# A change to a kernel

A Trainium2 kernel in Tile. Each change is traced through the code before it is run; then its result is given, and at the end why.

## The inputs

From the reference program:

~~~python
D_MODEL = 1024
BATCH = 1
SEQ = 512
DEPTH = 1
HEAD_DIM = 64
D_MIX = D_MODEL
NSA_WIDTH = D_MIX // 2
NSA_HEADS = NSA_WIDTH // HEAD_DIM
NSA_KV_HEADS = 2
NSA_GQA = NSA_HEADS // NSA_KV_HEADS
KV_WIDTH = NSA_KV_HEADS * HEAD_DIM
CMP_BLOCK = 32
CMP_STRIDE = 16
CMP_HIDDEN = 2 * HEAD_DIM
SEL_BLOCK = 64
SEL_TOPK = 16
WINDOW = 512
Q_BLOCK = 64
N_BRANCH = 3
RWKV_WIDTH = D_MIX - NSA_WIDTH
RWKV_HEADS = RWKV_WIDTH // HEAD_DIM
DECAY_LORA = 64
AAA_LORA = 64
GATE_LORA = 128
D_FF = 4 * D_MODEL
RMS_EPS = 1e-6
GN_EPS = HEAD_DIM * 1e-5
NEG_BIG = -1e30
FORCED_SCORE = 1e6
NSA_SIZES = (NSA_WIDTH,) + (KV_WIDTH,) * 6 + (NSA_HEADS * N_BRANCH,)
RWKV_SIZES = (RWKV_WIDTH,) * 3 + (DECAY_LORA, AAA_LORA, GATE_LORA)
NSA_COLS = sum(NSA_SIZES)
RWKV_COLS = sum(RWKV_SIZES)
D_IN_PROJ = NSA_COLS + RWKV_COLS
kernel_name = 'hybrid_nsa_rwkv7_layer'
_first_inputs = setup_inputs
_narrow_inputs = setup_inputs
~~~

The reference program's inputs, by name, type and shape:

~~~text
x: float32 [1, 512, 1024]
ln_mix_g: float32 [1, 1024]
w_in: float32 [1, 1024, 3096]
nsa_gate_b: float32 [1, 24]
q_norm_g: float32 [1, 64]
kc_norm_g: float32 [1, 64]
ks_norm_g: float32 [1, 64]
kw_norm_g: float32 [1, 64]
cmp_k_pos: float32 [1, 32, 64]
cmp_k_w1: float32 [1, 2048, 128]
cmp_k_w2: float32 [1, 128, 64]
cmp_v_pos: float32 [1, 32, 64]
cmp_v_w1: float32 [1, 2048, 128]
cmp_v_w2: float32 [1, 128, 64]
rwkv_mu: float32 [1, 1792]
rwkv_w0: float32 [1, 512]
rwkv_w2: float32 [1, 64, 512]
rwkv_a0: float32 [1, 512]
rwkv_a2: float32 [1, 64, 512]
rwkv_g2: float32 [1, 128, 512]
rwkv_k_k: float32 [1, 512]
rwkv_k_a: float32 [1, 512]
rwkv_r_k: float32 [1, 8, 64]
rwkv_lnx_w: float32 [1, 512]
rwkv_lnx_b: float32 [1, 512]
w_out: float32 [1, 1024, 1024]
ln_ffn_g: float32 [1, 1024]
w_ff1: float32 [1, 1024, 4096]
w_ff2: float32 [1, 4096, 1024]
~~~

## The kernel

This version passes the check below. Parts that the changes do not touch are left out, as marked.

~~~python
import math
from contextlib import ExitStack
import numpy as np
import concourse.bass as bass
import concourse.tile as tile
from concourse import mybir
from concourse._compat import with_exitstack
F32 = mybir.dt.float32
F32R = mybir.dt.float32r
I32 = mybir.dt.int32
AF = mybir.ActivationFunctionType
ALU = mybir.AluOpType
AX = mybir.AxisListType
T = 512
URGENT = ()
PIN_AT = -1
AHEAD = 4
LF, LA, PF = 1.0, 1.0, 1.0
D = 1024
NT = 4
KD = 8
NSA = 1304
RW0 = 1304
DFF = 4096
DECAY = math.exp(-0.5)
BIG = 1e33
PLACES = {
    'wr': (2144, 2), 'wh': (2144, 3), 'wl': (2144, 3), 'n8': (8192, 4), 'c': (2048, 6),
    'zk': (2048, 4), 'zr': (2048, 4), 'zv': (2048, 4), 'e': (2080, 5),
    'ar': (2048, 4), 'uv': (2048, 4), 'ga': (2048, 2), 'yl': (2048, 4), 'qu': (2048, 1), 'lv': (2048, 1),
    'bk': (6144, 1), 'inv': (1024, 6), 'x1': (1024, 1), 'sn': (1024, 2), 'yy': (2048, 2), 'o': (2048, 1),
    'kt': (2048, 8), 'vh': (2048, 4), 'qq': (2048, 7), 'tb': (2048, 1), 'cs': (1024, 3), 'pcm': (512, 4),
}
C_ID = 0
C_GM = 128
C_TRI = 256
C_LM = 384
C_EYE = 544
C_IND = 576
C_BS = 578
C_HM = 1090
C_N1 = 1092
C_DIST = 0
C_CD = 512
C_CV = 640
C_SLQ = 641
C_SLM = 649
C_N2 = 657
def make_consts():
    c = np.zeros((128, C_N1), np.float32)
    c2 = np.zeros((128, C_N2), np.float32)
    p = np.arange(128)
# ... lines 53 to 64 left out
    c[:, C_EYE:C_EYE + 32] = s32[:, None] == t32[None]
    d = p[:, None] - np.arange(512)[None] + 384
    c2[:, C_DIST:C_DIST + 512] = np.where(d >= 0, d, BIG)
    for i in range(4):
        dc = 128 * i + p[:, None] - 16 * t32[None] - 31
        c2[:, C_CD + 32 * i:C_CD + 32 * i + 32] = np.where((dc >= 0) & (t32[None] < 31), dc, BIG)
    c2[:, C_CV] = p >= 31
    c[:, C_IND:C_IND + 2] = p[:, None] // 64 == np.arange(2)[None]
    for e in range(2):
        for sl in range(2):
            m = (p[:, None] // 64 == e) & (p[None] // 64 == sl)
            c[:, C_BS + 128 * (2 * e + sl):C_BS + 128 * (2 * e + sl) + 128] = m
    c2[:, C_SLQ:C_SLQ + 8] = 2.0 ** np.arange(1, 9)
    c2[:, C_SLM:C_SLM + 8] = 2.0 ** -np.arange(1, 9)
    return np.concatenate([c, c2], axis=1)
@with_exitstack
def layer(ctx: ExitStack, tc: tile.TileContext, A, cst, out, dbg=None):
    nc = tc.nc
    PSUM = bass.MemoryType.PSUM
    V, S, G, PE = nc.vector, nc.scalar, nc.gpsimd, nc.tensor
    def dump(name, ap):
        if dbg and name in dbg:
            nc.sync.dma_start(dbg[name], ap)
    def bc(ap, shape):
        return ap.to_broadcast(shape)
    clock = [0.0]
    done = {}
    urgent = []
    PEE = mybir.EngineType.PE
    def pin(first, k0):
        new = [i_ for i_ in nc.cur_bb.bb.instructions[k0:] if i_.engine == PEE]
        if not new:
            return
        if first:
            urgent[:] = [new[PIN_AT if PIN_AT < 0 else min(PIN_AT, len(new) - 1)]]
        elif urgent:
            for i_ in new:
                tc.add_manual_dep(i_, urgent[0].name,
                                  mybir.DependencyInfo(mybir.DependencyClass.NoSync, mybir.DependencyReason.DATA),
                                  reason="order")
    def merge(streams):
        live = [[pr, n, g_, clock[0], None] for n, (pr, g_) in enumerate(streams)]
        while live:
            for s_ in live:
                if s_[4] is not None and s_[4]():
                    s_[4] = None
                    s_[3] = max(s_[3], clock[0])
            can = [s_ for s_ in live if s_[4] is None]
            assert can, [s_[0] for s_ in live]
            ready = [s_ for s_ in can if s_[3] <= clock[0]]
            if not ready:
                clock[0] = min(s_[3] for s_ in can)
                continue
            s_ = min(ready, key=lambda z: (z[0], z[1]))
            k0 = len(nc.cur_bb.bb.instructions)
            try:
                r_ = next(s_[2])
            except StopIteration:
                r_ = None
            pin(s_[0] in URGENT, k0)
            if r_ is None:
                live.remove(s_)
                continue
            if callable(r_):
                s_[4] = r_
            else:
                clock[0] += r_[0] * (PF if s_[0] in URGENT else 1)
                s_[3] = clock[0] + r_[1] * (LF if s_[0] in URGENT else 1) + (LA if s_[0] in URGENT else 0)
    cp = ctx.enter_context(tc.tile_pool(name="cp", bufs=1))
    sm = ctx.enter_context(tc.tile_pool(name="sm", bufs=2))
    up = ctx.enter_context(tc.tile_pool(name="up", bufs=1))
    psA = ctx.enter_context(tc.tile_pool(name="psA", bufs=1, space=PSUM))
    def bank(tag, n):
        return lambda shape, name, dt=F32: psA.tile(shape, dt, name=name, tag=tag, bufs=n)
    ps, pq_, pz_, pa_, pb_ = bank("ps", 2), bank("pq", 1), bank("pz", 1), bank("pa", 2), bank("pb", 2)
    def at(place, shape, name, dt=F32):
        size, n = PLACES[place]
        assert int(np.prod(shape[1:])) * 4 <= size
        return up.tile(shape, dt, name=name, tag=place, bufs=n)
    def cycle(*places):
        k = [0]
        def f(shape, name, dt=F32):
            k[0] += 1
            return at(places[(k[0] - 1) % len(places)], shape, name, dt)
        return f
    def small(n, name):
        return sm.tile([128, n], F32, name=name, tag=name)
    X = [[at('kt', [128, 512], "x") for _ in range(2)] for _ in range(NT)]
    def load_x(i):
        for b in range(2):
            nc.sync.dma_start(X[i][b], A['x'][0, i * 128:(i + 1) * 128, b * 512:(b + 1) * 512])
    for i in range(NT):
        load_x(i)
    CT = cp.tile([128, C_N1], F32, name="CT")
    nc.scalar.dma_start(CT, cst[:, 0:C_N1])
    ident = CT[:, C_ID:C_ID + 128]
    GM = CT[:, C_GM:C_GM + 128]
    TRI = CT[:, C_TRI:C_TRI + 128]
    IND = CT[:, C_IND:C_IND + 2]
    def gain_load(src, place):
        g_ = [at(place[b], [128, 512], "gain") for b in range(2)]
        for b in range(2):
            nc.scalar.dma_start(g_[b], src[0:1, b * 512:(b + 1) * 512].partition_broadcast(128))
        return g_
    g1 = gain_load(A['ln_mix_g'], ('vh', 'vh'))
    NV = 70
    vrow = at('vh', [NV, 128], "vrow")
    o = 0
    VO = {}
    def vload(key, src, rows):
        nonlocal o
        VO[key] = o
        nc.scalar.dma_start(vrow[o:o + rows, :], src)
        o += rows
    def vload_perm(key, src):
        nonlocal o
        VO[key] = o
        for p in range(2):
            nc.scalar.dma_start(
                vrow[o + 2 * p:o + 2 * p + 2, :].rearrange("e (f d) -> e f d", f=2),
                src[p * 256:(p + 1) * 256].rearrange("(f e d) -> e f d", f=2, e=2))
        o += 4
# ... lines 187 to 200 left out
    VEC = cp.tile([128, nv], F32, name="VEC")
    V.tensor_copy(VEC, pvec)
    def vec(key, j=0, n=1):
        return VEC[:, VO[key] + j:VO[key] + j + n]
    OMU = cp.tile([128, 14], F32, name="OMU")
    V.tensor_scalar(OMU, vec('mu', 0, 14), -1.0, 1.0, op0=ALU.mult, op1=ALU.add)
    KAH = cp.tile([128, 4], F32, name="KAH")
    V.tensor_scalar(KAH, vec('ka', 0, 4), 0.5, None, op0=ALU.mult)
    KAC = cp.tile([128, 4], F32, name="KAC")
    V.tensor_scalar(KAC, vec('ka', 0, 4), -0.5, 1.0, op0=ALU.mult, op1=ALU.add)
    def rsqrt(v, n, key, p=128):
        y = small(n, "rs_y" + key)[0:p]
        t = small(n, "rs_t" + key)[0:p]
        V.tensor_scalar(y.bitcast(I32), v.bitcast(I32), 1, None, op0=ALU.logical_shift_right)
        V.tensor_scalar(y.bitcast(I32), y.bitcast(I32), -1, 0x5f3759df, op0=ALU.mult, op1=ALU.add)
        for _ in range(3):
            V.scalar_tensor_tensor(t, y, -0.5, y, op0=ALU.mult, op1=ALU.mult)
            V.tensor_tensor(t, t, v, op=ALU.mult)
            V.scalar_tensor_tensor(y, t, 1.5, y, op0=ALU.add, op1=ALU.mult)
        return y
    w_raw, w_hi, w_lo = cycle('wr'), cycle('wh'), cycle('wl')
    def split(raw, shape, hi=None, lo=None):
        hi = (hi or w_hi)(shape, "whi", F32R)
        lo = (lo or w_lo)(shape, "wlo", F32R)
        S.copy(hi, raw)
        V.tensor_tensor(lo, raw, hi.bitcast(F32), op=ALU.subtract)
        return hi, lo
    def wload(src, a, b, perm=False, hi=None, lo=None):
        raw = w_raw([128, a, b], "wraw")
        nc.sync.dma_start(raw, src)
# ... lines 231 to 240 left out
        return hi, lo
    def mm3(o_, l, r, first, last):
        PE.matmul(o_, l[0], r[0], start=first, stop=False)
        PE.matmul(o_, l[0], r[1], start=False, stop=False)
        PE.matmul(o_, l[1], r[0], start=False, stop=last)
    def norm_T(i, x_, gain, NH_, NL_, place, pool, raw=None):
        ss = small(2, "ss")
        tmp = [at(place, [128, 512], "nt") for _ in range(2)]
# ... lines 249 to 263 left out
    XH = [at('n8', [128, NT, 4, 128], "XH", F32R) for _ in range(2)]
    XL = [at('n8', [128, NT, 4, 128], "XL", F32R) for _ in range(2)]
    for i in range(NT):
        norm_T(i, X[i], g1, XH, XL, 'qq', pa_)
    def xk(k, i0=0, i1=NT):
        return XH[k // 4][:, i0:i1, k % 4, :], XL[k // 4][:, i0:i1, k % 4, :]
    def xt(k, i):
        return XH[k // 4][:, i, k % 4, :], XL[k // 4][:, i, k % 4, :]
    w_in = A['w_in'][0].rearrange("(k p) n -> p k n", p=128)
    t4 = lambda ap: ap.rearrange("p (i t) -> p i t", t=128)
    SG = at('c', [128, T], "SG")
    THA = at('c', [128, T], "THA")
    XA = at('c', [128, T], "XA")
# ... lines 277 to 279 left out
    SEL = THA[96:104, :].rearrange("p (a b) -> p a b", b=64)
    RST = XA[96:104, :].rearrange("p (i t) -> p i t", i=NT)
# ... lines 282 to 291 left out
    Z = {}
    sh_at = cycle('yy', 'yy', 'o')
    def shift_mix(pa, m, outs):
        tmp = sh_at([128, T], "sh")
        G.memset(tmp[:, 0:1], 0.0)
        S.activation(tmp[:, 1:T], pa[:, 0:T - 1], AF.Copy, scale=vec('mu', m))
        n = T // len(outs)
        for i, o_ in enumerate(outs):
            V.scalar_tensor_tensor(o_, pa[:, i * n:(i + 1) * n], OMU[:, m:m + 1], tmp[:, i * n:(i + 1) * n],
                                   op0=ALU.mult, op1=ALU.add)
    BLOCKS = [(RW0 + 6 * 256, 256, False), (RW0 + 512, 256, False), (RW0 + 768, 256, False), (RW0, 256, False),
              (RW0 + 256, 256, False), (RW0 + 1024, 256, True), (RW0 + 1280, 256, True), (512, 256, False),
              (768, 268, False), (1036, 268, False), (0, 256, False), (256, 256, False)]
    PIECES = [(c0, n, perm, h) for c0, n, perm in BLOCKS for h in range(4)]
# ... lines 306 to 308 left out
    def piece(c0, h):
        while len(ahead) < 3 and pos_[0] < len(PIECES):
            c_, n, perm, h_ = PIECES[pos_[0]]
            first = pos_[0] < 4
            ahead.append((c_, h_, wload(w_in[:, 2 * h_:2 * h_ + 2, c_:c_ + n], 2, n, perm,
                                        cycle('zv') if first else None, cycle('zr') if first else None)))
            pos_[0] += 1
        c_, h_, w_ = ahead.pop(0)
        assert (c_, h_) == (c0, h)
        return w_
    def feat_cols(c0, use, halves=False):
        turn[0] ^= 1
        pas = [(pa_, pb_)[turn[0]]([128, T], "pa") for _ in range(2)]
        W = []
# ... lines 323 to 334 left out
        for j in range(2):
            use(j, pas[j])
    def zt(kind):
        Z[kind] = [at('z' + kind, [128, 4, 128], kind) for _ in range(NT)]
    def rw_in():
        WA = at('e', [128, T], "WA")
# ... lines 341 to 345 left out
        S.activation(SG, SG, AF.Tanh, scale=0.5)
        V.tensor_scalar(SG, SG, 0.5, 0.5, op0=ALU.mult, op1=ALU.add)
        pss = ps([128, NT, 8], "pss")
        def use_k(f, pa):
            shift_mix(pa, 4 + f, [z_[:, f, :] for z_ in Z['k']])
            sq = at('e', [128, NT, 128], "sq")
            for i in range(NT):
                S.activation(sq[:, i, :], Z['k'][i][:, f, :], AF.Square, scale=vec('kk', f))
            for i in range(NT):
                PE.matmul(pss[:, i, 2 * f:2 * f + 2], sq[:, i, :], IND, start=True, stop=True)
# ... lines 356 to 371 left out
    def rw_v():
        yield lambda: 'rw_kr' in done
        zt('v')
        for b in range(2):
            yield from feat_cols(RW0 + (4 + b) * 256,
                                 lambda j, pa: shift_mix(pa, 8 + 2 * b + j, [z_[:, 2 * b + j, :] for z_ in Z['v']]))
        done['rw_in'] = 1
    cv = lambda ap, c: ap[:, :, c * 64:(c + 1) * 64]
    c8 = lambda ap: ap.rearrange("p f (c t) -> p (f c) t", c=2)
    ROW = (slice(0, 64), slice(64, 128))
    ST = {}
    state = {'S': None}
    YR = [None] * NT
    def rw_prep(i):
        yield lambda: 'rw_kr' in done and (i < 1 or ('inv', i - 1) in done) and (i < 2 or ('chain', i - 2) in done)
        st = ST[i] = {}
        tok = slice(i * 128, (i + 1) * 128)
        ZR, ZK = Z['r'][i], Z['k'][i]
# ... lines 390 to 392 left out
        S.activation(u1, pu, AF.Tanh, scale=0.5)
        V.tensor_scalar(u1, u1, 1.0, None, op0=ALU.add)
        yield 0.9, 2.6
        pc = ps([128, 4, 128], "pc")
        for f in range(4):
            PE.matmul(pc[:, f, :], u1[:, f * 128:(f + 1) * 128], TRI, start=True, stop=True)
        PP = at('e', [128, 8, 65], "PP")
        IP = at('e', [128, 8, 64], "IP")
        DC = sm.tile([128, 8], F32, name="DC", tag="DC")
        G.memset(PP[:, :, 0:1], 1.0)
        S.activation(PP[:, :, 1:65], c8(pc), AF.Exp, scale=-0.5 * DECAY)
        S.activation(IP, c8(pc), AF.Exp, scale=0.5 * DECAY)
# ... lines 405 to 409 left out
        S.activation(ta, pa, AF.Tanh, scale=0.5)
        pb = ps([128, 4, 128], "pb")
        for f in range(4):
            PE.matmul(pb[:, f, :], SEL[:, 2 * f:2 * f + 2, :].rearrange("r a b -> r (a b)"),
                      RST[:, i, :], start=True, stop=True)
        kkn = at('e', [128, 4, 128], "kkn")
        mk = at('e', [128, 4, 128], "mk")
        for f in range(4):
            V.scalar_tensor_tensor(kkn[:, f, :], ZK[:, f, :], vec('kk', f), pb[:, f, :], op0=ALU.mult, op1=ALU.mult)
            V.tensor_scalar(mk[:, f, :], ta[:, f, :], KAH[:, f:f + 1], KAC[:, f:f + 1], op0=ALU.mult, op1=ALU.add)
        G.tensor_tensor(ZK, ZK, mk, op=ALU.mult)
        AR = [at('ar', [128, 4, 2, 64], "AR") for _ in range(2)]
        BK = at('bk', [128, 8, 3, 64], "BK")
        PPc = PP.rearrange("p (f c) t -> p f c t", c=2)
        for c in range(2):
            V.scalar_tensor_tensor(AR[c][:, :, 0, :], cv(kkn, c), -1.0, PPc[:, :, c, 0:64], op0=ALU.mult, op1=ALU.mult)
            G.tensor_tensor(AR[c][:, :, 1, :], cv(ZR, c), PPc[:, :, c, 1:65], op=ALU.mult)
        ba = at('e', [128, 4, 128], "ba")
        V.scalar_tensor_tensor(ba, ta, 1.0, kkn, op0=ALU.add, op1=ALU.mult)
        V.scalar_tensor_tensor(BK[:, :, 0, :], c8(ba), 0.5, IP, op0=ALU.mult, op1=ALU.mult)
        S.copy(BK[:, :, 2, :], BK[:, :, 0, :])
        G.tensor_tensor(BK[:, :, 1, :], c8(ZK), IP, op=ALU.mult)
        yield 2.6, 1.0
        yield lambda: i < 1 or ('prep', i - 1) in done
        GA = [at('ga', [128, 8, 64], f"GA{e}") for e in range(2)]
        YL = [[at('yl', [128, 4, 2, 64], f"YL{e}") for c in range(2)] for e in range(2)]
        for c in range(2):
            for e in range(2):
                pg = ps([128, 4, 2, 64], "pg")
                for f in range(4):
                    PE.matmul(pg[:, f], BK[ROW[e], 2 * f + c, e:e + 2, :].rearrange("p a b -> p (a b)"),
                              AR[c][ROW[e], f].rearrange("p a b -> p (a b)"), start=True, stop=True)
                cs = slice(4 * c, 4 * c + 4)
                V.tensor_tensor(GA[e][:, cs, :], pg[:, :, 0, :], bc(GM[:, None, 0:64], [128, 4, 64]), op=ALU.mult)
                V.tensor_tensor(YL[e][c][:, :, 1 - e, :], pg[:, :, 1, :], bc(GM[:, None, 64:128], [128, 4, 64]),
                                op=ALU.mult)
                yield 0.9, 0.0
        for e in range(2):
            pt = ps([128, 2, 4, 64], "ptb")
            for c in range(2):
                for f in range(4):
                    PE.transpose(pt[:, c, f, :], BK[ROW[e], 2 * f + c, e:e + 2, :].rearrange("p a b -> p (a b)"),
                                 ident[ROW[e], ROW[e]])
            for c in range(2):
                S.copy(YL[e][c][:, :, e, :], pt[:, c])
        yield 1.0, 2.5
        done['inv', i] = 1
        def values():
            ZV = Z['v'][i]
            pv = ps([128, 2, 2, 128], "pv")
            for c in range(2):
                for p in range(2):
                    for e in range(2):
                        PE.matmul(pv[ROW[1 - e], c, p, :], ZV[:, 2 * p + e, c * 64:(c + 1) * 64], ident,
                                  start=True, stop=True)
            UV = [at('uv', [128, 8, 64], f"UV{e}") for e in range(2)]
            for e in range(2):
                S.copy(UV[e][ROW[1 - e]], pv[ROW[1 - e]].rearrange("p c q (f d) -> p (c q f) d", f=2))
            rkp = at('e', [128, 4, 128], "rkp")
            for f in range(4):
                V.scalar_tensor_tensor(rkp[:, f, :], ZR[:, f, :], vec('rk', f), ZK[:, f, :], op0=ALU.mult, op1=ALU.mult)
            pbn = ps([128, 4, 128], "pbn")
            for p in range(2):
                for e in range(2):
                    for sl in range(2):
                        PE.matmul(pbn[:, 2 * p + e, :], CT[:, C_BS + 128 * (2 * e + sl):C_BS + 128 * (2 * e + sl) + 128],
                                  rkp[:, 2 * p + sl, :], start=sl == 0, stop=sl == 1)
            V.tensor_tensor(ZV, pbn, ZV, op=ALU.mult)
            st.update(UV=UV, ZV=ZV)
        if i:
            values()
            yield 3.0, 0.0
        QL = at('inv', [128, 8, 32], "QL")
# ... lines 483 to 486 left out
        def qm(l):
            t_ = at('inv', [128, 8, 32], "qm")
            (G if l else V).tensor_tensor(t_, QL, bc(CT[:, None, C_LM + 32 * l:C_LM + 32 * l + 32], [128, 8, 32]), op=ALU.mult)
            return t_
        Q = at('inv', [128, 8, 32], "Q")
        V.tensor_tensor(Q, qm(0), bc(CT[:, None, C_EYE:C_EYE + 32], [128, 8, 32]), op=ALU.add)
        def tr(q):
            t_ = at('inv', [128, 8, 32], "Tn")
            V.transpose(t_.rearrange("p a b -> p (a b)"), q.rearrange("p a b -> p (a b)"))
            return t_
        Tm = tr(Q)
        def mm32(o_, l, r):
            for b_ in range(8):
                for g in range(4):
                    rows = slice(32 * g, 32 * g + 32)
                    PE.matmul(o_[rows, b_, :], l[rows, b_, :], r[rows, b_, :], start=True, stop=True)
        for l in range(1, 5):
# ... lines 504 to 513 left out
            Q = tr(Tm)
# ... lines 515 to 531 left out
        QU = at('qu', [128, 8, 64], "QU")
# ... lines 533 to 541 left out
        UV = st['UV']
# ... lines 543 to 546 left out
        LV = at('lv', [128, 8, 64], "LV")
        S.copy(LV, pl)
        st.update(DC=DC, AR=AR, YL=YL, QU=QU, LV=LV)
        yield 0.9, 1.2
        done['prep', i] = 1
    def rw_chain(q):
        i, c = divmod(q, 2)
        st = ST[i]
        cs = slice(4 * c, 4 * c + 4)
        S_ = state['S']
        AR, UV, YL, QU, LV, DC = (st[k] for k in ('AR', 'UV', 'YL', 'QU', 'LV', 'DC'))
        if c == 0:
            st['YY'] = at('yy', [128, 8, 64], "YY")
        YY = st['YY']
        if q:
            pp = pq_([128, 4, 64], "pp")
            for f in range(4):
                for e in range(2):
                    PE.matmul(pp[ROW[e], f, :], AR[c][ROW[e], f, 0, :], S_[ROW[e], f, :], start=True, stop=True)
            yield 0.7, 0.8
            X1 = at('x1', [128, 4, 64], "X1")
            V.tensor_tensor(X1, pp, LV[:, cs, :], op=ALU.add)
        else:
            X1 = LV[:, cs, :]
        pu = pq_([128, 4, 64], "puu")
        for f in range(4):
            for e in range(2):
                PE.matmul(pu[ROW[e], f, :], QU[ROW[e], 4 * c + f, :], X1[ROW[e], f, :], start=True, stop=True)
        S.copy(UV[0][ROW[0], cs, :], pu[ROW[0]])
        V.tensor_copy(UV[1][ROW[1], cs, :], pu[ROW[1]])
        yield 0.7, 0.8
        py = pq_([128, 2, 4, 64], "py")
        for f in range(4):
            for e in range(2):
                uv = UV[e][:, 4 * c + f, :]
                if q:
                    PE.matmul(py[ROW[1 - e], e, f, :], AR[c][ROW[e], f, 1, :], S_[ROW[e], f, :],
                              start=True, stop=False)
                PE.matmul(py[ROW[1 - e], e, f, :], YL[e][c][:, f, 1 - e, :], uv, start=not q, stop=True)
                PE.matmul(py[ROW[e], e, f, :], YL[e][c][:, f, e, :], uv, start=True, stop=True)
        if q < 7:
            Sn = at('sn', [128, 4, 64], "Sn")
            dec = DC[:, c::2].unsqueeze(2)
            for e in range(2):
                if q:
                    V.tensor_tensor(Sn[ROW[e]], py[ROW[e], e], S_[ROW[e]], op=ALU.add)
                else:
                    V.tensor_copy(Sn[ROW[e]], py[ROW[e], e])
            V.tensor_tensor(Sn, Sn, bc(dec, [128, 4, 64]), op=ALU.mult)
            state['S'] = Sn
        for e in range(2):
            S.copy(YY[ROW[1 - e], cs, :], py[ROW[1 - e], e])
        yield 1.8, 1.5
    def rw_out(i):
        st = ST[i]
        YY = st['YY']
        mean = small(8, "mean")
        V.tensor_reduce(mean, YY, axis=AX.X, op=ALU.add)
        V.tensor_scalar(mean, mean, 1.0 / 64, None, op0=ALU.mult)
        V.tensor_tensor(YY, YY, bc(mean.unsqueeze(2), [128, 8, 64]), op=ALU.subtract)
# ... lines 607 to 609 left out
        V.tensor_reduce(var, sq, axis=AX.X, op=ALU.add)
        V.tensor_scalar(var, var, 1.0 / 64, 64e-5, op0=ALU.mult, op1=ALU.add)
        rs = rsqrt(var, 8, 'o')
        V.tensor_tensor(YY, YY, bc(rs.unsqueeze(2), [128, 8, 64]), op=ALU.mult)
        yield 0.0, 5.0
        pt = ps([128, 2, 2, 2, 64], "pty")
# ... lines 616 to 626 left out
        for kt in range(4):
            PE.matmul(pgt[:, kt, :], G2P[:, kt, :], SG[:, i * 128:(i + 1) * 128], start=True, stop=True)
        YR[i] = at('zk', [128, 4, 128], "YR")
        V.tensor_tensor(YR[i], Y1, pgt, op=ALU.mult)
# ... lines 631 to 633 left out
    def rw_scan():
        for i in range(NT):
            yield lambda: ('prep', i) in done
            yield from rw_chain(2 * i)
            yield from rw_chain(2 * i + 1)
            done['chain', i] = 1
    def rw_outs():
        for i in range(NT):
            yield lambda: ('chain', i) in done
            yield from rw_out(i)
    CT2 = cp.tile([128, C_N2], F32, name="CT2")
    nc.scalar.dma_start(CT2, cst[:, C_N1:C_N1 + C_N2])
    identr = cp.tile([128, 128], F32R, name="identr")
    DIST = CT2[:, C_DIST:C_DIST + 512]
    GK = cp.tile([128, 3, 64], F32, name="GK")
    GB = cp.tile([128, 24], F32, name="GB")
    GT = cp.tile([128, NT, 24], F32, name="GT")
    KCT = cp.tile([128, 2, 32], F32, name="KCT")
    VCM = cp.tile([128, 2, 4, 64], F32, name="VCM")
    W2C = cp.tile([128, 2, 64], F32, name="W2C")
    KT, VH, QT = {}, {}, {}
    YN = [None] * NT
    def nsa_consts():
        gq = at('cs', [128, 4, 64], "gq")
        for j, nm in enumerate(('q_norm_g', 'ks_norm_g', 'kw_norm_g', 'kc_norm_g')):
            nc.scalar.dma_start(gq[:, j, :], A[nm][0:1, :].partition_broadcast(128))
        for j in range(3):
            V.scalar_tensor_tensor(GK[:, j, :], gq[:, 0, :], -0.125, gq[:, 1 + j, :], op0=ALU.mult, op1=ALU.mult)
        nc.scalar.dma_start(GB, A['nsa_gate_b'][0:1, :].partition_broadcast(128))
        V.tensor_copy(identr, ident)
    def tok_cols(c0, n, use):
        pas = [(pa_ if i < 2 else pb_)([128, 512], "pa") for i in range(NT)]
        for h in range(4):
            hi, lo = piece(c0, h)
            for kk in range(2):
                k = 2 * h + kk
                for i in range(NT):
                    mm3(pas[i][:, 0:n], xt(k, i), (hi[:, kk, :], lo[:, kk, :]), k == 0, k == KD - 1)
                    if i % 2:
                        yield 0.7, 0.0
        for i in range(NT):
            use(i, pas[i][:, 0:n])
    def compress(kind, ckv):
        w1 = [at('kt', [128, 4, 128], "cw1") for _ in range(4)]
        w1v = A[('cmp_k_w1', 'cmp_v_w1')[kind]][0].rearrange("(a p) h -> p a h", p=128)
        for a_ in range(4):
            nc.sync.dma_start(w1[a_], w1v[:, 4 * a_:4 * a_ + 4])
        w2 = W2C[:, kind, :]
        nc.sync.dma_start(w2, A[('cmp_k_w2', 'cmp_v_w2')[kind]][0])
        XP = []
        for a in range(2):
            pos = vec('pk' if kind == 0 else 'pv', 8 * a, 8)
            xp = at('qq', [128, 8, 2, 31], "XP")
            for kv in range(2):
                x2 = ckv[kv][:, 16 * a:T]
# ... lines 689 to 700 left out
        V.tensor_scalar(t1, t1, 0.044715, 1.0, op0=ALU.mult, op1=ALU.add)
        V.tensor_tensor(t1, t1, ph, op=ALU.mult)
        S.activation(t1, t1, AF.Tanh, scale=math.sqrt(2.0 / math.pi))
        V.scalar_tensor_tensor(gl, t1, 1.0, ph, op0=ALU.add, op1=ALU.mult)
# ... lines 705 to 715 left out
        S.activation(cm, pc_, AF.Copy, scale=0.5)
# ... lines 717 to 737 left out
    def compress_both(ckv):
        for kind in range(2):
            yield from compress(kind, ckv[kind])
    def keys(b, kb):
# ... lines 742 to 746 left out
        V.tensor_reduce(s8, sq, axis=AX.X, op=ALU.add)
        V.tensor_scalar(s8, s8, 1.0 / 64, 1e-6, op0=ALU.mult, op1=ALU.add)
        r8 = rsqrt(s8, 8, 'kk')
        V.tensor_tensor(k8, k8, bc(r8.unsqueeze(2), [128, 8, 64]), op=ALU.mult)
        V.tensor_tensor(k8, k8, bc(GK[:, None, b, :], [128, 8, 64]), op=ALU.mult)
        KD = [[at('qq', [128, 4, 2, 64], "KD", F32R) for _ in range(2)] for _ in range(2)]
# ... lines 753 to 766 left out
    def queries(g, QR):
        sl = slice(16 * g, 16 * g + 16)
# ... lines 769 to 780 left out
            V.tensor_tensor(q8, q8, bc(r16[:, 8 * a:8 * a + 8].unsqueeze(2), [128, 8, 64]), op=ALU.mult)
        yield 0.0, 5.0
        for i in range(NT):
            QD = at('qq', [128, 4, 2, 64], "QD", F32R)
            qn = QR[i // 2][:, i % 2].rearrange("p (h d) -> p h d", d=64)
            S.copy(QD[:, :, 0, :], qn)
            V.tensor_tensor(QD[:, :, 1, :], qn, QD[:, :, 0, :].bitcast(F32), op=ALU.subtract)
            pq = pz_([128, 4, 128], "pq", F32R)
            for h in range(4):
                PE.transpose(pq[:, h, :], QD[:, h].rearrange("p a b -> p (a b)"), identr)
            QT[i, g] = at('qq', [128, 4, 128], "QT", F32R)
            S.copy(QT[i, g], pq)
            yield 0.9, 0.3
            done['q', i, g] = 1
    def nsa_in():
# ... lines 796 to 798 left out
        def cmp_in(j, pa):
            for kv in range(2):
                S.copy(ckv[j][kv][0:64, :], pa[ROW[kv], :])
                V.tensor_copy(ckv[j][kv][64:128, 0:T - 1], pa[ROW[kv], 1:T])
# ... lines 803 to 830 left out
        g_ = GT.rearrange("p i c -> p (i c)")
        S.activation(g_, g_, AF.Tanh, scale=0.5)
        V.tensor_scalar(g_, g_, 0.5, 0.5, op0=ALU.mult, op1=ALU.add)
# ... lines 834 to 836 left out
        for g in range(2):
            QR = [at('qq', [128, 2, 256], "QR") for _ in range(2)]
# ... lines 839 to 841 left out
    AT = {}
    UNITS = [(i, g) for i in range(NT) for g in range(2)]
    def attns(f_):
        for i, g in UNITS:
            yield from f_(i, g)
    def attn_scores(i, g):
        yield lambda: (UNITS.index((i, g)) < 2 or ('attn',) + UNITS[UNITS.index((i, g)) - 2] in done) and all(k in done for k in ('gates', ('cmp', 0), ('cmp', 1), ('keys', 0), ('keys', 1), ('q', i, g)))
        w = (i + 1) * 128
        hb = max(1, 512 // w) if w != 384 else 1
        gts = GT[:, i].rearrange("p (h b) -> p b h", b=3)[:, :, 4 * g:4 * g + 4]
        Qt = QT[i, g]
        pcs = pa_([128, 4, 32], "pcs")
        for h in range(4):
            PE.matmul(pcs[:, h, :], Qt[:, h, :].bitcast(F32), KCT[:, g, :], start=True, stop=True)
        pc = at('pcm', [128, 4, 32], "pcm")
        V.tensor_tensor(pc, pcs, bc(CT2[:, None, C_CD + 32 * i:C_CD + 32 * i + 32], [128, 4, 32]), op=ALU.add)
        mnc = small(4, "mnc")
        V.tensor_reduce(mnc, pc, axis=AX.X, op=ALU.min)
        V.tensor_tensor(pc, pc, bc(mnc.unsqueeze(2), [128, 4, 32]), op=ALU.subtract)
        V.tensor_tensor(pc, pc, bc(CT2[:, C_SLM + 4 * g:C_SLM + 4 * g + 4].unsqueeze(2), [128, 4, 32]), op=ALU.mult)
        S.activation(pc, pc, AF.Exp, scale=-1.0)
        zc = small(4, "zc")
        V.tensor_reduce(zc, pc, axis=AX.X, op=ALU.add)
        V.reciprocal(zc, zc)
        V.tensor_tensor(zc, zc, gts[:, 0], op=ALU.mult)
        V.tensor_tensor(pc, pc, bc(zc.unsqueeze(2), [128, 4, 32]), op=ALU.mult)
        yield 0.9, 0.0
        P, DG = [], []
        for br in range(2):
            P_ = at('n8', [128, 4, 512], "P")
# ... lines 872 to 889 left out
            G.tensor_tensor(dg, bc(ident[:, None, :], [128, 4, 128]), bc(z.unsqueeze(2), [128, 4, 128]), op=ALU.mult)
            P.append(P_)
            DG.append(dg)
        pct = pb_([128, 128], "pct")
        PE.transpose(pct, pc.rearrange("p h n -> p (h n)"), ident)
        pcT = at('pcm', [128, 128], "pcT")
        S.copy(pcT, pct)
        AT[i, g] = P, DG, pcT
        yield 0.9, 0.0
        done['sc', i, g] = 1
    def attn_values(i, g):
        yield lambda: ('sc', i, g) in done
        yield 0.0, 2.0
        P, DG, pcT = AT[i, g]
# ... lines 904 to 924 left out
        tb = at('tb', [64, 512], "tb")
# ... lines 926 to 934 left out
    WO = {}
    Y2 = [[None, None] for _ in range(NT)]
    NH, NL = [], []
    YS = {}
    WPL = [['uv'] * 4 + ['ar'] * 4 + ['ga'] * 2 + ['yl'] * 4 + ['qu', 'lv'], ['kt'] * 8 + ['qq'] * 7 + ['o']]
# ... lines 940 to 956 left out
    def ysplit():
        nxt = cycle(*['c'] * 6 + ['yy'] * 2)
        for i in range(NT):
            yield lambda: ('attn', i, 0) in done and ('attn', i, 1) in done and ('prep', NT - 1) in done
            YS['n', i] = split(YN[i], [128, 4, 128], nxt, cycle('vh'))
        for i in range(NT):
            yield lambda: ('out', i) in done
            YS['r', i] = split(YR[i], [128, 4, 128], nxt, cycle('e'))
# ... lines 965 to 977 left out
    TT = [[], []]
    def norms():
# ... lines 980 to 984 left out
        R = []
        for i in range(NT):
# ... lines 987 to 999 left out
            T_ = [at('e', [128, 4, 128], "traw") for _ in range(4)]
# ... lines 1001 to 1010 left out
    def spawn():
        while True:
            if 'nsa_in' in done:
                return
            yield 0.0, 1.0
    def late(pr, gens):
        return gens
# ... lines 1018 to 1052 left out
    def nk(k, i0, i1):
        return NH[k // 4][:, i0:i1, k % 4, :], NL[k // 4][:, i0:i1, k % 4, :]
    def tk(n, k):
        return TT[0][n][k // 2][:, k % 2, :], TT[1][n][k // 2][:, k % 2, :]
# ... lines 1057 to 1066 left out
        G.tensor_tensor(s1, q[1][0], q[1][1], op=ALU.add)
        yield split(q[0][0], sh, hi_at, lo_at)
        V.tensor_tensor(s2, s1, q[0][0], op=ALU.subtract)
        yield split(s2, sh, hi_at, lo_at)
        G.tensor_tensor(s3, q[0][0], q[1][0], op=ALU.subtract)
# ... lines 1072 to 1075 left out
        V.tensor_tensor(s4, q[0][1], s2, op=ALU.subtract)
        yield split(s4, sh, hi_at, lo_at)
    DIRECT = 2
    jobs = []
    def ahead_of(gens, n):
        buf = []
        for g_ in gens:
            for w_ in g_:
                buf.append(w_)
                if len(buf) > n:
                    yield buf.pop(0)
        yield from buf
    def direct(b):
        for h in range(4):
            yield wload(w1v[:, 2 * h:2 * h + 2, 256 * b:256 * b + 256], 2, 256, False,
                        hi_at if b else cycle('zk'), lo_at if b else cycle('ar'))
    def rows(half):
        for k in range(16 * half, 16 * half + 16):
            for b in range(2):
                yield wload(A['w_ff2'][0, k * 128:(k + 1) * 128, 512 * b:512 * b + 512].unsqueeze(1), 1, 512, False,
                            hi_at, lo_at)
# ... lines 1097 to 1100 left out
    H = []
    def pair_direct(b):
        pas = [(pb_ if b % 2 else ps)([128, T], "pa") for _ in range(2)]
        W = []
# ... lines 1105 to 1121 left out
    def pair_blocks(b):
        cc = [cc_at([128, T], "cc") for _ in range(2)]
        t1, u2, u3, u4 = (at('inv', [128, 256], "wu") for _ in range(4))
        def prod(rhs):
            p_ = next(bank8)([128, 256], "pw")
            hi, lo = next(weights)
            for k in range(4):
                r_ = rhs(k)
                mm3(t4(p_) if len(r_[0].shape) == 3 else p_, (hi[:, k, :], lo[:, k, :]), r_, k == 0, k == 3)
            return p_
        def plus(o_, *ab):
            V.tensor_tensor(o_, *ab, op=ALU.add)
# ... lines 1134 to 1148 left out
    def rounds(*a):
        while True:
            yield from a
# ... lines 1152 to 1175 left out
_INS = ['x', 'ln_mix_g', 'w_in', 'nsa_gate_b', 'q_norm_g', 'kc_norm_g', 'ks_norm_g', 'kw_norm_g',
# ... lines 1177 to 1179 left out
def kernel(**inputs):
# ... lines 1181 to 1184 left out
    for name in _INS:
        a = np.ascontiguousarray(inputs[name])
        arrays[f"in_{name}_dram"] = a
        args[name] = nc.dram_tensor(f"in_{name}_dram", a.shape, mybir.dt.from_np(a.dtype), kind="ExternalInput").ap()
    c = make_consts()
    arrays["in_consts_dram"] = c
    cst = nc.dram_tensor("in_consts_dram", c.shape, F32, kind="ExternalInput").ap()
    out = nc.dram_tensor("out_0_dram", (1, T, D), F32, kind="ExternalOutput").ap()
# ... lines 1193 to 1197 left out
~~~

## The check

Each version is built for the chip and then run in the instruction-level simulator with its race detector on. The run must end, and the outputs must be finite and agree with the reference within bounds. A version can fail by a data race, a semaphore race, a deadlock, NaN or inf, wrong values, a read of memory that it has not written, or a refusal by the build. The simulator fills memory that was never written with NaN and refuses most reads of bytes that still belong to an earlier tile. Tile gives a tile its slot at its first write; tiles of one tag take their slots in the order in which the code first writes them, while other ready work may be reordered; a deadlock over slots is found when the kernel is built.

## Change 1, to the kernel above

~~~diff
--- before.py
+++ after.py
@@ -12,10 +12,8 @@
 ALU = mybir.AluOpType
 AX = mybir.AxisListType
 T = 512
-URGENT = ()
-PIN_AT = -1
 AHEAD = 4
-LF, LA, PF = 1.0, 1.0, 1.0
+PIN, LOG, EPS = True, False, 0.1
 D = 1024
 NT = 4
 KD = 8
@@ -27,9 +25,9 @@
 PLACES = {
     'wr': (2144, 2), 'wh': (2144, 3), 'wl': (2144, 3), 'n8': (8192, 4), 'c': (2048, 6),
     'zk': (2048, 4), 'zr': (2048, 4), 'zv': (2048, 4), 'e': (2080, 5),
-    'ar': (2048, 4), 'uv': (2048, 4), 'ga': (2048, 2), 'yl': (2048, 4), 'qu': (2048, 1), 'lv': (2048, 1),
-    'bk': (6144, 1), 'inv': (1024, 6), 'x1': (1024, 1), 'sn': (1024, 2), 'yy': (2048, 2), 'o': (2048, 1),
-    'kt': (2048, 8), 'vh': (2048, 4), 'qq': (2048, 7), 'tb': (2048, 1), 'cs': (1024, 3), 'pcm': (512, 4),
+    'ar': (2048, 4), 'uv': (2048, 4), 'ga': (2048, 2), 'yl': (2048, 8), 'qu': (2048, 1), 'lv': (2048, 1),
+    'bk': (4096, 1), 'inv': (1024, 6), 'sn': (1024, 1), 'yy': (2048, 2), 'o': (2048, 1),
+    'kt': (2048, 8), 'vh': (2048, 4), 'qq': (2048, 7), 'tb': (2048, 1), 'cs': (1024, 4),
 }
 C_ID = 0
 C_GM = 128
@@ -38,8 +36,8 @@
 C_EYE = 544
 C_IND = 576
 C_BS = 578
-C_HM = 1090
-C_N1 = 1092
+C_HM = 706
+C_N1 = 708
 C_DIST = 0
 C_CD = 512
 C_CV = 640
@@ -70,13 +68,113 @@
         c2[:, C_CD + 32 * i:C_CD + 32 * i + 32] = np.where((dc >= 0) & (t32[None] < 31), dc, BIG)
     c2[:, C_CV] = p >= 31
     c[:, C_IND:C_IND + 2] = p[:, None] // 64 == np.arange(2)[None]
-    for e in range(2):
-        for sl in range(2):
-            m = (p[:, None] // 64 == e) & (p[None] // 64 == sl)
-            c[:, C_BS + 128 * (2 * e + sl):C_BS + 128 * (2 * e + sl) + 128] = m
+    c[:, C_BS:C_BS + 128] = p[:, None] // 64 == p[None] // 64
     c2[:, C_SLQ:C_SLQ + 8] = 2.0 ** np.arange(1, 9)
     c2[:, C_SLM:C_SLM + 8] = 2.0 ** -np.arange(1, 9)
     return np.concatenate([c, c2], axis=1)
+class Model:
+    def __init__(self, nc):
+        self.nc, self.at, self.prev = nc, 0, None
+        self.free_pe = 0.0
+        self.busy = {}
+        self.tiles = {}
+        self.tags = {}
+        self.tag_of = {}
+        self.dma = 0.0
+    def own(self, tile, tag, bufs):
+        self.tag_of[tile.name] = (tag, bufs)
+        return tile
+    @staticmethod
+    def region(ap):
+        (ps_, pn), *free = [tuple(z) for z in ap.ap]
+        f0 = ap.offset % ps_ if ps_ else ap.offset
+        p0 = ap.offset // ps_ if ps_ else 0
+        return p0, p0 + pn, f0, f0 + 1 + sum((n - 1) * abs(st) for st, n in free)
+    def last(self, name):
+        return max(self.tiles.get(name, {}).values(), default=0.0)
+    def slot(self, tag, bufs):
+        ends = sorted(self.last(n) for n in self.tags.get(tag, ()))
+        return ends[len(ends) - bufs] if len(ends) >= bufs else 0.0
+    def cost(self, i, outs, ins):
+        size = lambda ap: int(np.prod([z[1] for z in list(ap.ap)[1:]]))
+        n = max(size(z) for z in (outs or ins))
+        eng = str(i.engine).split('.')[-1]
+        if i.opcode == 'DMACopy':
+            return 'dma', 2.0, n * 128 * 4 / 180e3
+        if eng == 'PE':
+            m, k = size(ins[0]), list(ins[1].ap)[0][1] if len(ins) > 1 else 128
+            if ins[0].dtype == F32R and n >= 256:
+                return eng, n / 2400, 0
+            return eng, (1 if ins[0].dtype == F32R and 0 else 4) * max(n, m) / 2400 * max(0.5, k / 128), 0
+        n = max([n] + [size(z) for z in ins])
+        return eng, {'Activation': 0.11 + n / 1400, 'DVE': 0.065 + n / 960, 'Pool': 0.1 + 2.25 * n / 1000}[eng], 0.15
+    def feed(self):
+        new = self.nc.cur_bb.bb.instructions
+        n_all = len(new)
+        new = new[self.at:]
+        self.at = n_all
+        end_all = 0.0
+        for i in new:
+            get = lambda z: [x.bass_ap for x in z if hasattr(x, 'bass_ap')]
+            outs, ins = get(i.outs), get(i.ins)
+            if not outs:
+                continue
+            eng, cost, lat = self.cost(i, outs, ins)
+            start = 0.0
+            acc = []
+            for w, aps in ((1, outs), (0, ins)):
+                for ap in aps:
+                    t = ap.tensor
+                    psum = bass.MemoryType.PSUM in str(getattr(t, '_space', ''))
+                    reg = self.region(ap)
+                    if psum:
+                        reg = reg[:2] + (0, 512)
+                    acc.append((t.name, reg, w))
+                    if w and t.name not in self.tiles:
+                        self.tiles[t.name] = {}
+                        if t.name in self.tag_of:
+                            tag, bufs = self.tag_of[t.name]
+                            start = max(start, self.slot(tag, bufs))
+                            self.tags.setdefault(tag, []).append(t.name)
+                    for (p0, p1, f0, f1, w_, g_), e_ in self.tiles.get(t.name, {}).items():
+                        if (w or w_ or (psum and g_ != eng)) and p0 < reg[1] and reg[0] < p1 and f0 < reg[3] and reg[2] < f1 and not (g_ == eng == 'PE'):
+                            start = max(start, e_ - (0.1 if g_ == eng else 0.0))
+            if eng == 'PE':
+                start = max(start, self.free_pe)
+                self.free_pe = end = start + cost
+                end += 0.15
+                if PIN and self.prev:
+                    self.pin(i)
+                self.prev = i
+            elif eng == 'dma':
+                start = max(start, self.dma)
+                self.dma = start + lat
+                end = self.dma + cost
+            else:
+                iv = self.busy.setdefault(eng, [])
+                k = len(iv)
+                while k and iv[k - 1][1] > start:
+                    k -= 1
+                while k < len(iv) and iv[k][0] < start + cost:
+                    start = max(start, iv[k][1])
+                    k += 1
+                iv.insert(k, (start, start + cost))
+                end = start + cost + lat
+            end_all = max(end_all, end)
+            for name, reg, w in acc:
+                if name in self.tiles:
+                    self.tiles[name][reg + (w, eng)] = max(end, self.tiles[name].get(reg + (w, eng), 0.0))
+        return end_all
+    def pin(self, i):
+        self.tc.add_manual_dep(i, self.prev.name,
+                               mybir.DependencyInfo(mybir.DependencyClass.NoSync, mybir.DependencyReason.DATA),
+                               reason="order")
+    def ready(self, what, end, now):
+        if what is None:
+            return now
+        if isinstance(what, (int, float)):
+            return (end or now + what) if what > 0 else now
+        return max([now] + [self.slot(*z) if isinstance(z, tuple) else self.last(z.name) for z in what])
 @with_exitstack
 def layer(ctx: ExitStack, tc: tile.TileContext, A, cst, out, dbg=None):
     nc = tc.nc
@@ -89,19 +187,8 @@
         return ap.to_broadcast(shape)
     clock = [0.0]
     done = {}
-    urgent = []
-    PEE = mybir.EngineType.PE
-    def pin(first, k0):
-        new = [i_ for i_ in nc.cur_bb.bb.instructions[k0:] if i_.engine == PEE]
-        if not new:
-            return
-        if first:
-            urgent[:] = [new[PIN_AT if PIN_AT < 0 else min(PIN_AT, len(new) - 1)]]
-        elif urgent:
-            for i_ in new:
-                tc.add_manual_dep(i_, urgent[0].name,
-                                  mybir.DependencyInfo(mybir.DependencyClass.NoSync, mybir.DependencyReason.DATA),
-                                  reason="order")
+    model = Model(nc)
+    model.tc = tc
     def merge(streams):
         live = [[pr, n, g_, clock[0], None] for n, (pr, g_) in enumerate(streams)]
         while live:
@@ -111,36 +198,36 @@
                     s_[3] = max(s_[3], clock[0])
             can = [s_ for s_ in live if s_[4] is None]
             assert can, [s_[0] for s_ in live]
-            ready = [s_ for s_ in can if s_[3] <= clock[0]]
+            ready = [s_ for s_ in can if s_[3] <= clock[0] + EPS]
             if not ready:
                 clock[0] = min(s_[3] for s_ in can)
                 continue
             s_ = min(ready, key=lambda z: (z[0], z[1]))
-            k0 = len(nc.cur_bb.bb.instructions)
             try:
                 r_ = next(s_[2])
             except StopIteration:
                 r_ = None
-            pin(s_[0] in URGENT, k0)
+            end = model.feed()
+            clock[0] = max(clock[0], model.free_pe)
+            if LOG:
+                print('emit', s_[0], s_[1], 'clock %.2f end %.2f' % (clock[0], end), r_)
             if r_ is None:
                 live.remove(s_)
-                continue
-            if callable(r_):
+            elif callable(r_):
                 s_[4] = r_
             else:
-                clock[0] += r_[0] * (PF if s_[0] in URGENT else 1)
-                s_[3] = clock[0] + r_[1] * (LF if s_[0] in URGENT else 1) + (LA if s_[0] in URGENT else 0)
+                s_[3] = model.ready(r_[1], end, clock[0])
     cp = ctx.enter_context(tc.tile_pool(name="cp", bufs=1))
     sm = ctx.enter_context(tc.tile_pool(name="sm", bufs=2))
     up = ctx.enter_context(tc.tile_pool(name="up", bufs=1))
     psA = ctx.enter_context(tc.tile_pool(name="psA", bufs=1, space=PSUM))
     def bank(tag, n):
-        return lambda shape, name, dt=F32: psA.tile(shape, dt, name=name, tag=tag, bufs=n)
+        return lambda shape, name, dt=F32: model.own(psA.tile(shape, dt, name=name, tag=tag, bufs=n), tag, n)
     ps, pq_, pz_, pa_, pb_ = bank("ps", 2), bank("pq", 1), bank("pz", 1), bank("pa", 2), bank("pb", 2)
     def at(place, shape, name, dt=F32):
         size, n = PLACES[place]
         assert int(np.prod(shape[1:])) * 4 <= size
-        return up.tile(shape, dt, name=name, tag=place, bufs=n)
+        return model.own(up.tile(shape, dt, name=name, tag=place, bufs=n), place, n)
     def cycle(*places):
         k = [0]
         def f(shape, name, dt=F32):
@@ -148,7 +235,7 @@
             return at(places[(k[0] - 1) % len(places)], shape, name, dt)
         return f
     def small(n, name):
-        return sm.tile([128, n], F32, name=name, tag=name)
+        return sm.tile([128, n], F32, name=name, tag=name, bufs=1 if n == 32 else 2)
     X = [[at('kt', [128, 512], "x") for _ in range(2)] for _ in range(NT)]
     def load_x(i):
         for b in range(2):
@@ -419,16 +506,16 @@
             V.tensor_scalar(mk[:, f, :], ta[:, f, :], KAH[:, f:f + 1], KAC[:, f:f + 1], op0=ALU.mult, op1=ALU.add)
         G.tensor_tensor(ZK, ZK, mk, op=ALU.mult)
         AR = [at('ar', [128, 4, 2, 64], "AR") for _ in range(2)]
-        BK = at('bk', [128, 8, 3, 64], "BK")
+        BK = at('bk', [128, 8, 2, 64], "BK")
         PPc = PP.rearrange("p (f c) t -> p f c t", c=2)
         for c in range(2):
             V.scalar_tensor_tensor(AR[c][:, :, 0, :], cv(kkn, c), -1.0, PPc[:, :, c, 0:64], op0=ALU.mult, op1=ALU.mult)
             G.tensor_tensor(AR[c][:, :, 1, :], cv(ZR, c), PPc[:, :, c, 1:65], op=ALU.mult)
         ba = at('e', [128, 4, 128], "ba")
         V.scalar_tensor_tensor(ba, ta, 1.0, kkn, op0=ALU.add, op1=ALU.mult)
-        V.scalar_tensor_tensor(BK[:, :, 0, :], c8(ba), 0.5, IP, op0=ALU.mult, op1=ALU.mult)
-        S.copy(BK[:, :, 2, :], BK[:, :, 0, :])
-        G.tensor_tensor(BK[:, :, 1, :], c8(ZK), IP, op=ALU.mult)
+        for e in range(2):
+            V.scalar_tensor_tensor(BK[ROW[e], :, e, :], c8(ba)[ROW[e]], 0.5, IP[ROW[e]], op0=ALU.mult, op1=ALU.mult)
+            (V, G)[e].tensor_tensor(BK[ROW[e], :, 1 - e, :], c8(ZK)[ROW[e]], IP[ROW[e]], op=ALU.mult)
         yield 2.6, 1.0
         yield lambda: i < 1 or ('prep', i - 1) in done
         GA = [at('ga', [128, 8, 64], f"GA{e}") for e in range(2)]
@@ -437,7 +524,7 @@
             for e in range(2):
                 pg = ps([128, 4, 2, 64], "pg")
                 for f in range(4):
-                    PE.matmul(pg[:, f], BK[ROW[e], 2 * f + c, e:e + 2, :].rearrange("p a b -> p (a b)"),
+                    PE.matmul(pg[:, f], BK[ROW[e], 2 * f + c].rearrange("p a b -> p (a b)"),
                               AR[c][ROW[e], f].rearrange("p a b -> p (a b)"), start=True, stop=True)
                 cs = slice(4 * c, 4 * c + 4)
                 V.tensor_tensor(GA[e][:, cs, :], pg[:, :, 0, :], bc(GM[:, None, 0:64], [128, 4, 64]), op=ALU.mult)
@@ -448,7 +535,7 @@
             pt = ps([128, 2, 4, 64], "ptb")
             for c in range(2):
                 for f in range(4):
-                    PE.transpose(pt[:, c, f, :], BK[ROW[e], 2 * f + c, e:e + 2, :].rearrange("p a b -> p (a b)"),
+                    PE.transpose(pt[:, c, f, :], BK[ROW[e], 2 * f + c].rearrange("p a b -> p (a b)"),
                                  ident[ROW[e], ROW[e]])
             for c in range(2):
                 S.copy(YL[e][c][:, :, e, :], pt[:, c])
@@ -472,8 +559,8 @@
             for p in range(2):
                 for e in range(2):
                     for sl in range(2):
-                        PE.matmul(pbn[:, 2 * p + e, :], CT[:, C_BS + 128 * (2 * e + sl):C_BS + 128 * (2 * e + sl) + 128],
-                                  rkp[:, 2 * p + sl, :], start=sl == 0, stop=sl == 1)
+                        PE.matmul(pbn[ROW[sl], 2 * p + e, :], CT[:, C_BS + 64 * e:C_BS + 64 * e + 64],
+                                  rkp[:, 2 * p + sl, :], start=True, stop=True)
             V.tensor_tensor(ZV, pbn, ZV, op=ALU.mult)
             st.update(UV=UV, ZV=ZV)
         if i:
@@ -564,10 +651,8 @@
                 for e in range(2):
                     PE.matmul(pp[ROW[e], f, :], AR[c][ROW[e], f, 0, :], S_[ROW[e], f, :], start=True, stop=True)
             yield 0.7, 0.8
-            X1 = at('x1', [128, 4, 64], "X1")
-            V.tensor_tensor(X1, pp, LV[:, cs, :], op=ALU.add)
-        else:
-            X1 = LV[:, cs, :]
+            V.tensor_tensor(LV[:, cs, :], pp, LV[:, cs, :], op=ALU.add)
+        X1 = LV[:, cs, :]
         pu = pq_([128, 4, 64], "puu")
         for f in range(4):
             for e in range(2):
@@ -585,7 +670,7 @@
                 PE.matmul(py[ROW[1 - e], e, f, :], YL[e][c][:, f, 1 - e, :], uv, start=not q, stop=True)
                 PE.matmul(py[ROW[e], e, f, :], YL[e][c][:, f, e, :], uv, start=True, stop=True)
         if q < 7:
-            Sn = at('sn', [128, 4, 64], "Sn")
+            Sn = S_ if q else at('sn', [128, 4, 64], "Sn")
             dec = DC[:, c::2].unsqueeze(2)
             for e in range(2):
                 if q:
@@ -650,7 +735,6 @@
     GT = cp.tile([128, NT, 24], F32, name="GT")
     KCT = cp.tile([128, 2, 32], F32, name="KCT")
     VCM = cp.tile([128, 2, 4, 64], F32, name="VCM")
-    W2C = cp.tile([128, 2, 64], F32, name="W2C")
     KT, VH, QT = {}, {}, {}
     YN = [None] * NT
     def nsa_consts():
@@ -678,7 +762,7 @@
         w1v = A[('cmp_k_w1', 'cmp_v_w1')[kind]][0].rearrange("(a p) h -> p a h", p=128)
         for a_ in range(4):
             nc.sync.dma_start(w1[a_], w1v[:, 4 * a_:4 * a_ + 4])
-        w2 = W2C[:, kind, :]
+        w2 = at('cs', [128, 64], "cw2")
         nc.sync.dma_start(w2, A[('cmp_k_w2', 'cmp_v_w2')[kind]][0])
         XP = []
         for a in range(2):
@@ -853,7 +937,7 @@
         pcs = pa_([128, 4, 32], "pcs")
         for h in range(4):
             PE.matmul(pcs[:, h, :], Qt[:, h, :].bitcast(F32), KCT[:, g, :], start=True, stop=True)
-        pc = at('pcm', [128, 4, 32], "pcm")
+        pc = at('cs', [128, 4, 32], "pcm")
         V.tensor_tensor(pc, pcs, bc(CT2[:, None, C_CD + 32 * i:C_CD + 32 * i + 32], [128, 4, 32]), op=ALU.add)
         mnc = small(4, "mnc")
         V.tensor_reduce(mnc, pc, axis=AX.X, op=ALU.min)
@@ -892,7 +976,7 @@
             DG.append(dg)
         pct = pb_([128, 128], "pct")
         PE.transpose(pct, pc.rearrange("p h n -> p (h n)"), ident)
-        pcT = at('pcm', [128, 128], "pcT")
+        pcT = at('cs', [128, 128], "pcT")
         S.copy(pcT, pct)
         AT[i, g] = P, DG, pcT
         yield 0.9, 0.0
~~~

### Trace

1. The diff in order.
   - Constants: `URGENT`, `PIN_AT`, `LF/LA/PF` go; `PIN, LOG, EPS` come.
   - `PLACES`: `yl` 4 to 8, `bk` 6144 to 4096 bytes, `sn` 2 to 1, `cs` 3 to 4; `x1` and `pcm` are removed.
   - `C_HM` 706, `C_N1` 708; the four `C_BS` masks become one of 128 columns.
   - A `Model` class estimates times and pins PE instructions. `merge` takes its clock from it, and `bank` and `at` register tiles with it.
   - `small` uses one buffer when n is 32.
   - `BK` has two planes, written per 64-row half; its readers take both planes.
   - `pbn` becomes single matmuls into row halves.
   - `X1` becomes `LV` in place, and `Sn` is updated in place.
   - `W2C` becomes a `cs` tile; `pcm` and `pcT` move to `cs`.

2. Constants. 578 + 128 = 706 and 706 + 2 = 708, so the mask ends where `C_HM` starts. `CT` loads `cst[:, 0:C_N1]` and `CT2` loads from `C_N1`, both by name. `C_EYE` and `C_IND` stay below 578. `make_consts` is partly left out; the `C_HM` writer is unseen but the name is kept.

3. `BK`. Formerly planes 0, 1, 2 held b, k, b. Half 0 read planes 0:2 = (b, k) and half 1 read 1:3 = (k, b). Now for e=0, plane 0 = b and plane 1 = k on rows 0-63. For e=1, plane 1 = b and plane 0 = k on rows 64-127. The readers `BK[ROW[e], 2 * f + c]` see (b, k) and (k, b), as before. The bytes are 8·2·64·4 = 4096, exactly the place. Every half and plane is written. Each operand pair starts on the same partition (0 or 64), so no VectorE input pair starts in different quadrants. The G operation for e=1 has only SBUF operands. `ZK` is multiplied by `mk` before both k writes.

4. `pbn`. Formerly, output rows of half sl received the sum over partitions of half e of `rkp[:, 2p+sl]`, the other half receiving zeros and accumulation joining them. Now `CT[:, C_BS + 64 * e:C_BS + 64 * e + 64]` is 1 exactly for p//64 == e, and the output is `pbn[ROW[sl], 2 * p + e, :]`. For p=0, e=1, sl=1: columns 642-705, rows 64-127, slot 1, same sum. Does `start=True` in one bank spoil a neighbour? The Trainium skill's PSUM page says that it clears bits, not data, over the bank and the written quadrants. Each region has one matmul and nothing accumulates later. All 128 rows of four slots are written before V reads.

5. `LV` in place. For q=1, `V.tensor_tensor(LV[:, cs, :], pp, LV[:, cs, :])` reads one PSUM input and one SBUF input and writes the same elements. Each `cs` half belongs to one q, so no half is added to twice. `puu` reads `X1 = LV[:, cs, :]` afterwards and Tile tracks it. For q=0 no add occurs, as formerly.

6. `Sn` in place. q=0 writes a fresh tile through two `tensor_copy` halves. For q=3 the matmuls into `pp` and `py` read `S_` first, then V adds `py` and multiplies by `dec`, so the old state is consumed before the overwrite. At q=6 the last update happens; q=7 only reads. One slot suffices because there is only one tile, and Tile orders the write behind the PE reads.

7. `cs`. `cw2` needs 256 bytes, `pc` and `pcT` 512, the place 1024. `compress` gains one live `cs` tile and the tag gains one slot. The scores wait for both `('cmp', ...)` flags and for the unit two back, so at most pc, pcT of two units are live: four. Other `cs` users in the left-out parts of `attn_values` are not guessed at. `w2` is written by its DMA before use; [0] of cmp_k_w2 is 128 x 64.

8. Space. The places now sum to 200608 bytes; the change adds 8192 + 1024 and removes 2048 + 1024 + 1024 + 2048, a growth of 3072. `cp` shrinks by 384·4 = 1536 for `CT` and 512 for `W2C`, so the net is +1024 less 128 per n=32 tag. Visible `cp`: CT 2832, CT2 2628, VEC about 280, OMU/KAH/KAC 88, identr 512, GK 768, GB 96, GT 384, KCT 256, VCM 2048, about 9892 together. That gives 210500 against about 208 KiB, about 212800. About 2300 bytes remain for `sm`. The visible small tiles (DC 64, mean 64, the rsqrt pairs) run to a few hundred, and the n=32, n=16 and n=8 ones to perhaps 1500. Part of `sm` is left out, so the total cannot be closed; the visible part fits.

9. `small` with one buffer for n=32. The tag is the name, so two live tiles with different names do not collide. The callers with 32 values are unseen (`rw_in` has `pss` of 4·8 = 32, a one-time stage).

10. The pin. Formerly `URGENT = ()` made `pin` add nothing. Now each PE instruction emitted up to the end of `merge` gets a NoSync edge to the previous one in emission order. Every edge points backwards, so the edges alone form no cycle. Could one form with slots? A PE instruction P would need a slot freed only by a PE reader emitted after P.
    - `yl`: four tiles per i. With four slots, `YL` of i+1 would wait on chain i; eight slots remove that.
    - `ar`, `uv`: two per i with four slots; prep i waits for `('chain', i - 2) in done`.
    - `bk`: prep i waits for `('inv', i - 1)`, set after the last transpose of `BK`.
    - `ga`: gated by `('prep', i - 1)`.
    - `x1` is gone.

11. `qu` and `lv` keep one slot. `S.copy(LV, pl)` for i+1 waits on chain i's reads of `LV`, and it holds a PSUM bank meanwhile. If further PE work on that bank is emitted before chain i's `puu`, the pin closes a cycle. Chain i is released at `('prep', i)`, the same moment that prep i+1 passes its gate, and prep i+1 still has `pg`, transposes, values and four inverse levels before `QU` and `LV`. Chain i has about seven short yields. Prep i+2 cannot start before `('chain', i)`. So the natural order puts chain i first, though priorities are in unseen lines.

12. `merge` progress. `spawn` yields `0.0, 1.0` with nothing emitted: end is 0.0, so `end or now + what` gives now + 1. With nothing ready, the clock jumps to the minimum `s_[3]`, which exceeds clock + 0.1. No livelock in printed generators. Data gates remain the `done` flags, so new emission orders keep producers before readers.

13. `Model` code. `feed` only reads instructions and skips those without outs. `self.tc` is set by `model.tc = tc` before the first `pin`. `slot` with fewer than bufs ends returns 0.0. `ready` handles numbers, the only visible second values.

14. Weighing. The arithmetic rewrites in steps 3 to 6 are exact, and Tile supplies the waits. The riskiest new element is the full PE order beside single-slot `qu` and `lv`. What closes it, as far as printed, is `yl` at 8 with the `('chain', i - 2)` gate. After that comes the narrow SBUF margin. The forecast is a pass, with a slot deadlock as the main alternative.

Verdict before the run: it passes the check (chance of passing: 66 in 100).

### Result

The version deadlocked.

~~~text
DeadlockException: Deadlock detected!
Tile gain_6007 (needed by I-6009, InstDMACopy from kernel.py::254) is waiting for a slot of tag 'qu' of pool 'up' (bufs=1); all of that tag's slots are held by whi_4615.
Tile gain_6008 (needed by I-6010, InstDMACopy from kernel.py::254) is waiting for a slot of tag 'lv' of pool 'up' (bufs=1); all of that tag's slots are held by wlo_4616.
Tile QD_4752 (needed by I-4753, InstTensorCopy from kernel.py::870) is waiting for a slot of tag 'qq' of pool 'up' (bufs=7); all of that tag's slots are held by QR_4386, QT_4505, QT_4521, QT_4537, QT_4730, QT_4740, QT_4750.
If the tiles on a line above must be live at the same time, raise bufs= for their tag or give some of them another tag.
  line 1277, in kernel: with tile.TileContext(nc, schedule_with_timeline_sim=True) as tc:
~~~

## Trying a fix

The third line is the root. By their numbers and order the seven `qq` holders are likely one `QR` of g=1, three `QT` of g=0 and `QT` 0 to 2 of g=1; `QD_4752` is then the eighth tile, for i=3. Only `attn_scores(0, 0)` has freed a `QT`; the next is freed by unit (0, 1). Without PE edges its matmuls could overtake. `self.pin(i)` chains every PE instruction emitted up to the end of `merge`, so scores emitted after these transposes wait behind them, and they wait for `QD`. Holders of `qu` and `lv` likely wait behind that chain too. Emission must put unit (0, 1) first. An eighth `qq` slot costs 2048 of about 2300 bytes; a gate in `queries` costs none. It also holds i=1 and i=2, which need one freed `QT`, behind unit (0, 0).

~~~diff
--- before.py
+++ after.py
@@ -866,4 +866,6 @@
         yield 0.0, 5.0
         for i in range(NT):
+            if g and i:
+                yield lambda: ('sc', 0, i // 3) in done
             QD = at('qq', [128, 4, 2, 64], "QD", F32R)
             qn = QR[i // 2][:, i % 2].rearrange("p (h d) -> p h d", d=64)
~~~

At i=3 of g=1 the `QT` of both units of block 0 then have all their readers earlier in PE order, so `QD` makes seven tiles in `qq`. Unit (0, 1) needs only `('q', 0, 1)`, which is set before. No space is added. The risks are a left-out caller of `queries` that cannot pass on a callable, and another slot cycle under the full PE order, which this one hid. A pass is somewhat more likely than not. Chance of passing: 66 in 100.

The patched version passed the check.

The run confirms that the gate removes the reported deadlock and that no other fault follows under the check; the patched version was not run on a chip. It cures the fault and gives up some freedom: tiles 1 to 3 of g=1 wait for `('sc', ...)`, which is set after the whole of `attn_scores`, later than the `QT` reads. The message names the holders; which `i` and `g` each one had stays a reading of ids, and lines that may read `QT` are left out. Unit (0, 1) does not need only `('q', 0, 1)`: it also waits for the `gates`, `cmp` and `keys` flags, as unit (0, 0) does.

## Why change 1 failed

The rule comes from the code and the message: under a full PE order, the matmuls that free a slot have to be emitted before the transposes of the tile that waits for it. In the kernel before the change, no PE edges were added, so score matmuls emitted later could be scheduled ahead of those transposes. The same seven slots then sufficed. The change also gives `merge` another clock, which can alter the order of emission; no run separates that from the PE edges.

On a chip. The build stops while the instructions are being ordered, so no program exists and nothing reaches a chip.

The trace in hindsight. Step 10 went wrong. It asked the right question, whether a PE instruction could need a slot freed only by a PE reader emitted later, but tested it only on `yl`, `ar`, `uv`, `bk` and `ga`; step 11 added `qu` and `lv`. No step visited `'qq': (2048, 7)`. In `queries` the loop emits `QD`, the transposes and `QT[i, g]` with no gate on earlier scores: eight `QT` in all, one more than the slots, before counting `QR` and `QD`.

Step 12's remark that `done` flags keep producers before readers is true but says nothing of slots being released. Step 14 named the `yl` slots and the `('chain', i - 2)` gate as the closing lines; they do not touch `qq`. Step 13's statement that `feed` only reads instructions is false as well: `feed` calls `self.pin(i)`, which adds the PE edges.

To carry over. When a change pins a whole engine to emission order, count for every shared tag, not only the resized ones, the tiles live at each first write, and, where they outnumber its slots, check that the pinned instructions that free a slot, or on which its freeing depends, are emitted before the pinned instructions that depend on the tile waiting for it.
